# A change to a kernel

A Trainium2 kernel in raw Bass for eight cores. Each change is traced through the code before it is run; then its result is given, and at the end why.

## The inputs

From the reference program:

~~~python
D_MODEL = 1024
BATCH = 4
SEQ = 8192
DEPTH = 1
GLA_HEADS = 4
GLA_DV = D_MODEL // GLA_HEADS
GLA_DK = GLA_DV // 2
GLA_RANK = 16
GLA_TAU = 16.0
GLA_CHUNK = 64
SWA_HD = 64
SWA_HEADS = D_MODEL // SWA_HD
SWA_KV_HEADS = 2
SWA_WINDOW = 128
ROPE_DIM = SWA_HD // 4
ROPE_THETA = 500000.0
D_FF = 2816
CONV_W = 3
N_BRANCH = 2
LN_EPS = 1e-5
RMS_EPS = 1e-6
ALPHA = (2.0 * DEPTH) ** 0.25
BETA = (8.0 * DEPTH) ** -0.25
N_MOD = 6
SPLITS = (
    GLA_HEADS * GLA_DK,
    GLA_HEADS * GLA_DK,
    GLA_HEADS * GLA_DV,
    GLA_HEADS * GLA_DV,
    GLA_RANK,
    SWA_HEADS * SWA_HD,
    SWA_KV_HEADS * SWA_HD,
    SWA_KV_HEADS * SWA_HD,
    N_BRANCH * D_MODEL,
)
D_IN = sum(SPLITS)
SPLIT_POINTS = tuple(int(v) for v in np.cumsum(SPLITS)[:-1])
def setup_inputs(seed: int = 0) -> dict:
    key = jax.random.key(seed)
    ks = jax.random.split(key, 20)
    f32 = jnp.float32
    L, D = DEPTH, D_MODEL
    nrm = lambda k, shape, s: jax.random.normal(k, shape, f32) * s
    return {
        "x": nrm(ks[0], (BATCH, SEQ, D), 1.0),
        "c": nrm(ks[1], (BATCH, D), 1.0),
        "positions": jnp.broadcast_to(jnp.arange(SEQ, dtype=jnp.int32), (BATCH, SEQ)),
        "w_ada": nrm(ks[2], (L, D, N_MOD * D), 0.5 * D ** -0.5),
        "b_ada": nrm(ks[3], (L, N_MOD * D), 0.01),
        "w_in": nrm(ks[4], (L, D, D_IN), D ** -0.5),
        "gla_w_lr": nrm(ks[5], (L, GLA_RANK, GLA_HEADS * GLA_DK), GLA_RANK ** -0.5),
        "gla_b_lr": nrm(ks[6], (L, GLA_HEADS * GLA_DK), 0.01),
        "gla_norm_g": 1.0 + nrm(ks[7], (L, GLA_DV), 0.01),
        "swa_sinks": nrm(ks[8], (L, SWA_HEADS), 1.0),
        "w_o": nrm(ks[9], (L, D, D), BETA * D ** -0.5),
        "ln1_g": 1.0 + nrm(ks[10], (L, D), 0.01),
        "ln1_b": nrm(ks[11], (L, D), 0.01),
        "w_up": nrm(ks[12], (L, D, 2 * D_FF), D ** -0.5),
        "conv_w": nrm(ks[13], (L, CONV_W, 2 * D_FF), CONV_W ** -0.5),
        "conv_b": nrm(ks[14], (L, 2 * D_FF), 0.01),
        "w_down": nrm(ks[15], (L, D_FF, D), BETA * D_FF ** -0.5),
        "ln2_g": 1.0 + nrm(ks[16], (L, D), 0.01),
        "ln2_b": nrm(ks[17], (L, D), 0.01),
    }
~~~

## The kernel

This version passes the check below. Parts that the changes do not touch are left out, as marked.

~~~python
import numpy as np
from contextlib import ExitStack
import concourse.bass as bass
import concourse.mybir as mybir
from concourse.bass_utils import run_bass_kernel_spmd
F32 = mybir.dt.float32
BF16 = mybir.dt.bfloat16
I32 = mybir.dt.int32
AF = mybir.ActivationFunctionType
ALU = mybir.AluOpType
D = 1024
KC = 8
# ... lines 13 to 22 left out
NPRE = 31
NSUB = 33
NTILE = 8
GROUPS = [list(range(i, min(i + 4, NPRE))) for i in range(0, NPRE, 4)]
NG = len(GROUPS)
ROWS = {0: (0, 1, 2, 3), 1: (4, 5, 6, 7), 2: (8, 9, 10), 3: (11,)}
SBUF_BASE = 16512
SBUF_END = 229344
class Sig:
    def __init__(self, nc, st, name):
        self.sem = st.enter_context(nc.semaphore(name))
# ... lines 34 to 39 left out
    def landed(self, *event):
        self.n += 16
        self.value[event] = self.n
        return 16
    def of(self, *event):
        return self.value[event] if self.counted else 1
# ... lines 46 to 51 left out
class Region:
    def __init__(self, nc, start, end):
        self.nc, self.at, self.end = nc, start, end
    def put(self, name, shape, dt=F32):
        size = int(np.prod(shape[1:])) * (2 if dt == BF16 else 4)
        start = self.at
        self.at = (start + size + 31) // 32 * 32
        assert self.at <= self.end, (name, self.at, self.end)
        return self.nc.alloc_sbuf_tensor_at(name, list(shape), dt, offset=start)
# ... lines 61 to 84 left out
POOL_PRE = [("ln0", "b", 0), ("ln", "n", 0), ("ln", "n", 1), ("ln", "n", 2), ("ln", "n", 3), ("casts", "g", 0)]
def mix_steps(step):
    out = []
    for s in range(NSUB):
# ... lines 89 to 101 stand in the diff
POOL_STEP = [("kv", "s", 0), ("ln1", "w", 0), ("ln", "n", 0), ("qb", "s", 1), ("D", "s", 0), ("y", "t", 0), ("ga", "s", 1)]
PE_JOIN = {("v", 0, 0): [("GT", 0, 0)], ("v", 0, 1): [("GT", 0, 1)], ("qb", 0, 0): [("S", 0, 0), ("GT", 0, 2)], ("qb", 0, 1): [("S", 0, 1), ("GT", 0, 3)],
           ("D", 0, 0): [("S", 0, 2)], ("q", 0, 0): [("S", 0, 3)]}
ACT_JOIN = {("z", 0, 0): [("GT", 0, 0)], ("v", 0, 1): [("S", 0, 0)], ("qb", 0, 0): [("GT", 0, 2), ("S", 0, 1)], ("qb", 0, 1): [("S", 0, 2)],
# ... lines 106 to 110 left out
def joined(order, places):
    out = []
    for unit in order:
        out.append(unit)
# ... lines 115 to 124 stand in the diff
            ("sc", LAST, 3), ("o", LAST, 0), ("fst", 0, 1), ("pv", LAST, 0), ("fxT", 0, 1), ("fst", 0, 2), ("pt", LAST, 1), ("fst", 0, 3), ("fxT", 0, 3), ("pv", LAST, 1),
            ("fhalo", 0, 2), ("fedge", 0, 0), ("fup", 0, 0), ("fup", 0, 1), ("fup", 0, 2), ("wo", LAST, 0), ("wo", LAST, 1), ("ln1", LAST, 0), ("fup", 0, 3),
            ("fup", 0, 4)]
POOL_TURN = [("finit", 0, 0), ("fst", -1, 0), ("ln1", PREV, 0), ("fst", 0, 0), ("fst", 0, 1), ("fst", 0, 2), ("fst", 0, 3), ("y", LAST, 0), ("fup", 0, 0),
# ... lines 129 to 153 left out
def build():
# ... lines 155 to 185 left out
    with st:
        def sig(name):
            return Sig(nc, st, name)
# ... lines 189 to 198 left out
        ident_bf = Region(nc, ident_at, SBUF_END).put("ident_bf", [128, 128], BF16)
# ... lines 200 to 212 left out
        modcol = creg.put("modcol", [128, 2, KC])
# ... lines 214 to 217 left out
        kT = creg.put("kT", [128, 2, 128], BF16)
# ... lines 219 to 237 left out
        r2 = Region(nc, p2_at, c_start)
        zt = r2.put("zt", [128, 512])
        qtm_at = r2.at
        qtm = r2.put("qtm", [128, 16, 64], BF16)
        late_at = r2.at
        ln_bc = r2.put("ln_bc", [128, 2, D])
        P = r2.put("P", [128, 16, 128], BF16)
# ... lines 245 to 249 left out
        xn = r2.put("xn", [128, D], BF16)
        hT0 = r2.put("hT0", [128, KC, 128], BF16)
        E1 = r2.put("E1", [128, 512])
        E2 = r2.put("E2", [128, 512])
        hTs = [hT0, r2.put("hT1", [128, KC, 128], BF16)]
        acc_at = r2.at
# ... lines 256 to 261 stand in the diff
        Tm = r2.put("Tm", [128, 4, 256], BF16)
        AT = r2.put("AT", [128, 4, 128], BF16)
        kqT = r2.put("kqT", [128, 8, 128], BF16)
        va = [r2.put("va0", [128, D], BF16), va1]
        qT = r2.put("qT", [128, 8, 128], BF16)
        sq = r2.put("sq", [128, 256], BF16)
        r2.at += 512
        RA = r2.put("RA", [128, D], BF16)
        SB = r2.put("SB", [128, D], BF16)
# ... lines 271 to 274 left out
        tb_at = r2.at
        tb = r2.put("tb", [128, D])
        ktm = r2.put("ktm", [128, 128], BF16)
        ybf = Region(nc, p2_at, early_end).put("ybf", [128, D], BF16)
# ... lines 279 to 284 stand in the diff
        kTM = r0.put("kTM", [128, 4, 512], BF16)
        r1 = Region(nc, p2_at, early_end)
        pt_ = [r1.put("pt%d" % i, [128, 512]) for i in range(2)]
# ... lines 288 to 293 left out
        hTp = r1.put("hTp", [128, KC, 512], BF16)
        G = r1.put("G", [128, 4, D])
        sc1row = Region(nc, late_at, early_end).put("sc1row", [128, D])
        GT = Region(nc, late_at + 4096, early_end).put("GT", [128, 4, KC, 128], BF16)
# ... lines 298 to 301 left out
        al.at = p2_at + 2048
        posi = al.put("posi", [128, NSUB + 1], I32)
        al.at = p2_at + 4096
# ... lines 305 to 317 left out
        r3.at = early_end
# ... lines 319 to 322 left out
        h2T = r3.put("h2T", [128, KC, 512], BF16)
        assert r3.at == acc_at
        acc = [r3.put("acc%d" % i, [128, 512]) for i in range(5)]
# ... lines 326 to 329 left out
        r3.at = c_start
# ... lines 331 to 349 left out
        PE_MIX, ACT_MIX, DVE_MIX, POOL_MIX = (joined([("xT", 0, 0)] + mix_steps(step), places) for step, places in (
            (PE_STEP, PE_JOIN), (ACT_STEP, ACT_JOIN), (DVE_STEP, DVE_JOIN), (POOL_STEP, POOL_JOIN)))
# ... lines 352 to 359 left out
        for name, i, a in PE_MIX:
            if name == "fup":
                acc_uses += [("up", i, a, 0), ("up", i, a, 1)]
            elif name == "fdown":
                acc_uses += [("down", i, a)]
        aidx = {key: i for i, key in enumerate(acc_uses)}
# ... lines 366 to 371 stand in the diff
        d_x = [sig("d_x%d" % i) for i in range(4)]
        d_xo = [sig("d_xo%d" % i) for i in range(4)]
        d_stage = [sig("d_stage%d" % i) for i in range(2)]
        d_wup = [sig("d_wup%d" % i) for i in range(11)]
        d_wdn = [sig("d_wdn%d" % i) for i in range(3)]
        d_xa = [sig("d_xa%d" % i) for i in range(2)]
# ... lines 378 to 387 stand in the diff
                "cp", "m", "AT", "U", "ein", "qm", "km", "PT", "den", "tb", "tb2", "ya", "RA", "x", "h2T", "halo", "edge", "acc", "dn"))
        g_init, g_rstd, g_wo, g_ktm, g_qtm, g_T, g_RA, g_y, g_aff, g_init3, g_edge, g_f, g_out = (
            sig("g_" + n) for n in ("init", "rstd", "wo", "ktm", "qtm", "T", "RA", "y", "aff", "init3", "edge", "f", "out"))
# ... lines 391 to 405 left out
        def sync_program(sy):
            def const(s, dst, src):
                sy.dma_start(out=dst, in_=src).then_inc(s.sem, s.landed())
            def load_x(m):
                src = x_main[m * 128:(m + 1) * 128, :] if m >= 0 else x_pre[(m + NPRE) * 128:(m + NPRE + 1) * 128, :]
                if m >= 4:
                    sy.wait_ge(d_xo[xslot(m - 4)].sem, d_xo[xslot(m - 4)].of(m - 4))
                elif m - 4 >= -NPRE:
                    sy.wait_ge(a_xn.sem, a_xn.of(m - 4))
                sy.dma_start(out=xr[xslot(m)][:, :], in_=src).then_inc(d_x[xslot(m)].sem, d_x[xslot(m)].landed(m))
            def load_rowb(i):
                v, hh = ADA[i]
                sy.dma_start(out=rowb[i % 2][:, :], in_=b_ada_d[:, v * D + hh * 512:v * D + hh * 512 + 512]).then_inc(
                    d_rowb[i % 2].sem, d_rowb[i % 2].landed(i))
            def row(i):
                v, hh = ADA[i]
                sy.wait_ge(v_row.sem, v_row.of(i))
                sy.dma_start(out=s_rows[v:v + 1, hh * 512:hh * 512 + 512], in_=rowb[i % 2][:, :]).then_inc(
                    d_rowo[i % 2].sem, d_rowo[i % 2].landed(i))
                if i + 2 < 12:
                    sy.wait_ge(d_rowo[i % 2].sem, d_rowo[i % 2].of(i))
# ... lines 427 to 450 left out
            for i in range(2):
                sy.wait_ge(d_rowo[i].sem, d_rowo[i].of(10 + i))
            const(d_sh1, sh1row[:, :], s_rows[0:1, :].partition_broadcast(128))
            sy.wait_ge(v_kout.sem, v_kout.of(NG - 1, 3))
            const(d_sc1, sc1row[:, :], s_rows[1:2, :].partition_broadcast(128))
            sy.wait_ge(p_pre.sem, p_pre.of("GT", 3))
            sy.wait_ge(v_Gb.sem, v_Gb.of(3))
            const(d_gate1, gate1[:, :], s_rows[2:3, :].partition_broadcast(128))
            for kc in range(KC):
                if kc >= 2:
                    sy.wait_ge(g_wo.sem, g_wo.of(kc - 2))
                sy.dma_start(out=stage[kc % 2][:, :], in_=w_o_d[kc * 128:(kc + 1) * 128, :]).then_inc(d_stage[kc % 2].sem, d_stage[kc % 2].landed(kc))
            sy.wait_ge(p_pre.sem, p_pre.of("S", 3))
            for i in range(2):
                sy.dma_start(out=ln_bc[:, i, :], in_=ln_rows_d[i:i + 1, :].partition_broadcast(128)).then_inc(d_lnbc.sem, d_lnbc.landed(i))
            def store_x1(t):
                sy.wait_ge(g_aff.sem, g_aff.of(t))
                sy.dma_start(out=s_x1[t * 128:(t + 1) * 128, :], in_=xr[xslot(t)][:, :]).then_inc(d_xo[xslot(t)].sem, d_xo[xslot(t)].landed(t))
            def load_up(j0, j1):
                for j in range(j0, j1):
                    key = up_key[j]
                    sy.wait_ge(p_mix.sem, p_mix.of(key[0], LAST, key[1]))
                    sy.dma_start(out=w_up[j][:, :, :], in_=s_up.rearrange("(k p) c -> p k c", p=128)[:, :, j * 512:(j + 1) * 512]).then_inc(
                        d_wup[j].sem, d_wup[j].landed())
            def load_down(i):
                k0, k1 = ((0, 8), (8, 16), (16, 22))[i]
                sy.dma_start(out=w_down[:, k0:k1, :], in_=s_down.rearrange("(k p) c -> p k c", p=128)[:, k0:k1, :]).then_inc(d_wdn[i].sem, d_wdn[i].landed())
            def load_xa(i, s):
                k = lidx3[("ln", i, s)]
                if k >= 2:
                    sy.wait_ge(a_xn.sem, a_xn.of(*ln3s[k - 2][1:]))
                r0 = 128 + i * 512 + s * 128 if i >= 0 else 0
                if k < 2:
                    t = (NSUB - 4, NSUB - 3)[k]
                    sy.wait_ge(d_xo[xslot(t)].sem, d_xo[xslot(t)].of(t))
                sy.wait_ge(d_xo[xslot(r0 // 128)].sem, d_xo[xslot(r0 // 128)].of(r0 // 128))
                sy.dma_start(out=xas[k % 2][:, :], in_=s_x1[r0:r0 + 128, :]).then_inc(d_xa[k % 2].sem, d_xa[k % 2].landed(i, s))
            def load_xb(i, s):
                k = 4 * i + s
                if k >= 2:
                    u = k - 2
                    sy.wait_ge(d_out[k % 2].sem, d_out[k % 2].of(u // 4, u % 4))
                else:
                    t = (LAST, PREV)[k]
# ... lines 495 to 506 stand in the diff
            load_xa(0, 0)
            sy.wait_ge(v_ropeq.sem, v_ropeq.of(LAST, 1))
            sy.wait_ge(p_mix.sem, p_mix.of("z", LAST))
            with nc.allow_non_contiguous_dma("1024 values"):
                for v in range(2):
                    sy.dma_start(out=mod3[:, v, :], in_=cols(s_rows[3 + v:4 + v, :])).then_inc(d_mod3.sem, d_mod3.landed(v))
            for n, (dst, src) in enumerate(((cw[:, :, :], cw_col_d.rearrange("p (a b) -> p a b", a=3)), (cb[:, :], cb_col_d[:, :]), (flag3[:, :], flag_d[:, :]))):
                sy.dma_start(out=dst, in_=src).then_inc(d_c3.sem, d_c3.landed(n))
# ... lines 515 to 521 left out
            sy.wait_ge(d_cast_down.sem, d_cast_down.of(10))
            sy.wait_ge(p_mix.sem, p_mix.of("wo", LAST, 1))
# ... lines 524 to 527 left out
            for n, (dst, src) in enumerate(((gate2[:, :], s_rows[5:6, :].partition_broadcast(128)), (ln3[:, 0, :], ln_rows_d[2:3, :].partition_broadcast(128)),
                                            (ln3[:, 1, :], ln_rows_d[3:4, :].partition_broadcast(128)))):
                sy.dma_start(out=dst, in_=src).then_inc(d_late.sem, d_late.landed(n))
# ... lines 531 to 534 left out
            for name, i, a in FFN:
# ... lines 536 to 539 left out
                elif name == "fb":
                    sy.wait_ge(g_out.sem, g_out.of(i, a))
                    k = 4 * i + a
                    sy.dma_start(out=out_d[k * 128:(k + 1) * 128, :], in_=xbs[k % 2][:, :]).then_inc(d_out[k % 2].sem, d_out[k % 2].landed(i, a))
                    if k + 2 < 4 * NTILE:
                        load_xb((k + 2) // 4, (k + 2) % 4)
            for k in (4 * NTILE - 2, 4 * NTILE - 1):
                sy.wait_ge(d_out[k % 2].sem, d_out[k % 2].of(k // 4, k % 4))
        def tensor_program(te):
            rings = {"a": (0, 1, 2, 3), "k": (4, 5, 6, 7), "proj": (1, 2, 3), "up": (0, 1, 2, 3), "down": (4, 5), "xt": (6, 7)}
            turn, freed = {}, {}
            def take(ring, use, s, *event):
                if type(ring) is int:
                    b = ring
                else:
                    i = turn.get(ring, 0)
                    turn[ring] = i + 1
                    b = rings[ring][i % len(rings[ring])]
                if b in freed:
                    s0, event0 = freed[b]
                    te.wait_ge(s0.sem, s0.of(*event0))
                freed[b] = (s, event)
                bank_of[use] = b
                return banks[b]
            def done(m, s, *event):
                m.then_inc(s.sem, s.up(*event))
# ... lines 566 to 571 left out
            def pre_xT(g, i):
                n = len(GROUPS[g])
                bkb = take("a", ("pxT", g, i), a_hTp if i % 2 == 0 else v_hTp, g, i)[:, :].bitcast(BF16)
                if i == 0:
                    te.wait_ge(a_xn.sem, a_xn.of(GROUPS[g][-1] - NPRE))
# ... lines 577 to 581 left out
            def pre_lra(g, a):
# ... lines 583 to 586 left out
                te.wait_ge(a_hTp.sem, a_hTp.of(g, 2))
# ... lines 588 to 591 left out
            def pre_z(g, h):
                W = 128 * len(GROUPS[g])
                bk = take("a", ("pz", g, h), v_ls, g, h)
                if h == 0:
                    te.wait_ge(a_lraP.sem, a_lraP.of(g))
# ... lines 597 to 615 left out
            def pre_G(g, i):
# ... lines 617 to 619 left out
                te.wait_ge(a_kTM.sem, a_kTM.of(g, 1))
# ... lines 621 to 629 left out
            def GT_(g, h):
# ... lines 631 to 635 left out
            def S_(g, h):
# ... lines 637 to 656 left out
            def xT(n, a):
                te.wait_ge(a_xn.sem, a_xn.of(n))
# ... lines 659 to 666 left out
            def proj(use, s, rhs, s0, *event, ring="proj"):
                bk = take(ring, use, s0, *event)
                for kc in range(KC):
                    m = te.matmul(bk[:, 0:rhs.shape[2]], lhsT=hTs[s % 2][:, kc, :], rhs=rhs[:, kc, :], start=(kc == 0), stop=(kc == KC - 1))
                done(m, p_mix, *use)
            def have_w(s, key):
                if s == 0:
# ... lines 674 to 680 stand in the diff
                done(m, p_mix, "lra", s)
            def kv(s, a):
                proj(("kv", s), s, w_sm[:, :, 16:272], v_ropek, s, ring=0)
            def z(s, a):
                bk = take("proj", ("z", s), v_ls, s)
                te.wait_ge(a_lra.sem, a_lra.of(s))
# ... lines 687 to 690 left out
            def qb(s, j):
# ... lines 692 to 701 left out
            def ga(s, j):
                have_w(s, ("ga", j))
                proj(("ga", s, j), s, w512[("ga", j)], a_RA, s, j)
            def gb(s, j):
                have_w(s, ("gb", j))
                proj(("gb", s, j), s, w512[("gb", j)], a_SB, s, j)
            def D_(s, a):
                bk = take("proj", ("D", s), a_E, s)
                te.wait_ge(v_ls.sem, v_ls.of(s))
                done(te.matmul(bk[:, :], lhsT=tri, rhs=zt[:, :], start=True, stop=True), p_mix, "D", s, 0)
                bk = take(0, ("Lc", s), v_ein, s)
# ... lines 713 to 730 stand in the diff
                for i in range(2):
                    bk = take(4 + i, ("U", t, i), v_U, t, 2 * i + 1)
                    for h in (2 * i, 2 * i + 1):
                        m = te.matmul(bk[:, (h % 2) * 256:(h % 2) * 256 + 256], lhsT=km[:, h * 128:(h + 1) * 128],
                                      rhs=va[t % 2][:, h * 256:(h + 1) * 256], start=True, stop=True)
                    done(m, p_mix, "U", t, i)
            def o_(t, a):
                te.wait_ge(v_AT.sem, v_AT.of(t))
                te.wait_ge(g_T.sem, g_T.of(t))
                for i in range(2):
                    bk = take(6 + i, ("o", t, i), v_ya, t, 2 * i + 1)
# ... lines 742 to 753 stand in the diff
                        rows_ = slice(g * 64, g * 64 + 64)
                        m = te.matmul(bks[g][:, i * 256:(i + 1) * 256], lhsT=qT[rows_, 2 * u + i, :], rhs=kT[rows_, :, :].rearrange("p a k -> p (a k)"),
                                      start=True, stop=True)
                done(m, p_mix, "sc", t, u)
            def pt(t, i):
                bkb = take(4, ("pt", t, i), v_PT, t, i)[:, :].bitcast(BF16)
                te.wait_ge(a_P.sem, a_P.of(t, 2 * i + 1))
# ... lines 761 to 763 left out
            def pv(t, i):
# ... lines 765 to 769 left out
                for j in range(8):
                    g, r = j // 4, j % 4
                    at = (g * 3 + r) * 65 if r < 3 else (g * 2 + i) * 65
                    oap = (own if r < 3 else shared)[:, at:at + 65]
                    te.matmul(oap, lhsT=PTc[:, j, :], rhs=vb[:, vslot(t), g, :], start=True, stop=False)
# ... lines 775 to 787 stand in the diff
            def y(t, a):
                bkb = take(4, ("y", t), a_yT, t)[:, :].bitcast(BF16)
                te.wait_ge(g_y.sem, g_y.of(t))
# ... lines 791 to 793 left out
            def wo(t, j):
                bk = take("proj", ("wo", t, j), v_x, t, j)
                te.wait_ge(a_yT.sem, a_yT.of(t))
# ... lines 797 to 808 left out
            def xT3(i, s):
                bkb = take("xt" if i > 0 else "proj", ("xT3", i, s), *((a_h2T, i, s) if s % 2 == 0 else (v_h2T, i, s)))[:, :].bitcast(BF16)
                te.wait_ge(a_xn.sem, a_xn.of(i, s))
# ... lines 812 to 814 left out
            def halo_(i, piece):
                bk = take(0, ("halo",), v_halo) if piece == 0 else banks[bank_of[("halo",)]]
                if piece == 0:
                    te.wait_ge(a_h2T.sem, a_h2T.of(-1, 0))
# ... lines 819 to 825 left out
            def up(i, p):
                if p == 0:
                    te.wait_ge(a_h2T.sem, a_h2T.of(i, 2))
# ... lines 829 to 836 left out
            def down(i, g):
                s, half = g // 2, g % 2
                bk = take("down", ("down", i, g), v_dn, i, g, "psum")
                for kk in range(22):
                    if i == 0 and g == 0 and kk in (0, 8, 16):
                        te.wait_ge(d_wdn[kk // 8].sem, d_wdn[kk // 8].of())
                    if g == 0:
                        te.wait_ge(g_f.sem, g_f.of(i, kk))
# ... lines 845 to 851 stand in the diff
                if name in units:
                    units[name](s, a)
        def scalar_program(ac):
            def full(s, use, *event):
                ac.wait_ge(s.sem, s.of(*event))
                return banks[bank_of[use]]
            def after(s, *event):
                ac.wait_ge(s.sem, s.of(*event))
            def act(out, in_, func, s, *event, **kw):
                ac.activation(out=out, in_=in_, func=func, **kw).then_inc(s.sem, s.up(*event))
# ... lines 862 to 871 left out
            def trig(g, a):
# ... lines 873 to 920 left out
            def GT_(g, h):
                bkb = full(p_pre, ("GT", h), "GT", h)[:, :].bitcast(BF16).rearrange("p (k f) -> p k f", k=KC)
                act(GT[:, h, :, :], bkb, AF.Copy, a_GT, h)
            def S_(g, h):
                bk = full(p_pre, ("S", h), "S", h)
                act(U[:, h, :], bk[:, 0:256], AF.Copy, a_U, h)
            def kv(s, a):
# ... lines 928 to 935 left out
                act(ktm[:, :].rearrange("p (g d) -> p g d", g=2)[:, :, 16:64], bk[:, 0:128].rearrange("p (g d) -> p g d", g=2)[:, :, 16:64],
                    AF.Copy, a_kv, s)
            def ln0(g, a):
                ln(0, 0)
# ... lines 940 to 947 stand in the diff
            def xT(n, a):
# ... lines 949 to 956 stand in the diff
            def lra(s, a):
                bk = full(p_mix, ("lra", s), "lra", s)
                if s:
# ... lines 960 to 970 left out
            def v(s, j):
                bk = full(p_mix, ("v", s, j), "v", s, j)
                if s >= 2 and j == 0:
                    after(p_mix, "o", s - 2, 1)
# ... lines 975 to 985 stand in the diff
                    after(p_mix, "pt", t - 1, 1)
                cs = kslot(t)
                for g in range(2):
                    view = banks[bank_of[("sc", t, u, g)]][:, :].rearrange("p (i s k) -> p i s k", i=2, s=2)
# ... lines 990 to 992 left out
                if u == 3:
                    after(v_m, t, "e")
                    act(esum[:, :], esum[:, :], AF.Exp, a_es, t)
# ... lines 996 to 1002 stand in the diff
            def D_(s, a):
                bk = full(p_mix, ("D", s), "D", s, 0)
                if s:
# ... lines 1006 to 1012 left out
            def o_(t, a):
# ... lines 1014 to 1031 left out
            def ga(s, j):
# ... lines 1033 to 1035 left out
                act(RA[:, j * 512:(j + 1) * 512], bk[:, :], AF.Tanh, a_RA, s, j, scale=0.5)
            def gb(s, j):
                bk = full(p_mix, ("gb", s, j), "gb", s, j)
                if s and j == 0:
# ... lines 1040 to 1056 stand in the diff
                after(g_rstd, ("ln1", t))
                act(xr[xslot(t)][:, :], xr[xslot(t)][:, :], AF.Identity, a_norm, t, scale=rn[:, par, 1:2], bias=rn[:, par, 2:3])
            run_units = {"ln": pre_ln, "trig": trig, "xT": pre_xT, "lra": pre_lra, "z": pre_z, "w": pre_k, "kT": pre_kT, "ln0": ln0}
            for name, g, a in ACT_RUN:
# ... lines 1061 to 1099 left out
            def gelu(i, p):
# ... lines 1101 to 1103 left out
            def up(i, p):
                for e in range(2):
# ... lines 1106 to 1113 left out
                    act(a[:, :], bk[:, :], AF.Identity, a_acc, i, p, e, scale=cw[:, 2, c:c + 1], bias=cb[:, c:c + 1])
                if p:
                    gelu(i, p - 1)
# ... lines 1117 to 1123 stand in the diff
                if name in units:
                    units[name](s, a)
        def vector_program(ve):
            def full(s, use, *event):
                ve.wait_ge(s.sem, s.of(*event))
                return banks[bank_of[use]]
            def after(s, *event):
                ve.wait_ge(s.sem, s.of(*event))
            def done(m, s, *event):
                m.then_inc(s.sem, s.up(*event))
# ... lines 1134 to 1183 left out
                done(ve.tensor_scalar(out=modcol[:, 1, :], in0=modcol[:, 1, :], scalar1=1.0, scalar2=None, op0=ALU.add), v_one, "col")
            def norm(key, x, st_, mv_, index, keys):
# ... lines 1186 to 1258 left out
            def GT_(g, h):
# ... lines 1260 to 1268 left out
            def kv(s, a):
# ... lines 1270 to 1277 left out
                done(rotate(bk[:, 0:128], 2, 0, s, "k"), v_ropek, s)
            def ln0(g, a):
                ln(0, 0)
            def ln(n, a):
# ... lines 1282 to 1292 stand in the diff
                                          scalar2=modcol[:, 0, kc:kc + 1], op0=ALU.mult, op1=ALU.add), v_hT, *((n,) if c == 3 else (n, c)))
            def z(s, a):
                after(a_z, s, "ln")
                bk = banks[bank_of[("z", s)]]
                done(ve.scalar_tensor_tensor(out=zt[:, :], in0=bk[:, :], scalar=0.0, in1=zt[:, :], op0=ALU.min, op1=ALU.subtract), v_ls, s)
            def sc(t, u):
# ... lines 1299 to 1320 left out
            def A_(t, a):
# ... lines 1322 to 1341 left out
            def qb(s, j):
# ... lines 1343 to 1346 left out
            def D_(s, a):
# ... lines 1348 to 1355 left out
                after(v_ein, s, "in")
                done(ve.tensor_copy(out=ll[:, :], in_=l2[:, :, 1]), v_ein, s)
            def q(s, a):
# ... lines 1359 to 1365 stand in the diff
                after(a_E, s)
                if s:
                    after(p_mix, "U", s - 1, 1)
                done(ve.tensor_tensor(out=km[:, :], in0=bk[:, :], in1=E2[:, :], op=ALU.mult), v_km, s)
            def o_(t, a):
# ... lines 1371 to 1410 left out
            def ga(s, j):
# ... lines 1412 to 1415 left out
            def wo(t, j):
# ... lines 1417 to 1419 left out
            def ln1(t, a):
# ... lines 1421 to 1500 left out
            units = {"Gb": Gb_, "GT": GT_, "ln": ln, "xT": xT, "kv": kv, "z": z, "sc": sc, "A": A_, "U": U_, "qb": qb, "D": D_, "q": q, "k": k, "o": o_, "pt": pt, "pv": pv,
# ... lines 1502 to 1506 left out
        def pool_program(po):
            def after(s, *event):
                po.wait_ge(s.sem, s.of(*event))
            def done(m, s, *event):
                m.then_inc(s.sem, s.up(*event))
            def cast(dst, c0, n, s):
                po.dma_start(out=dst[:, :, :], in_=w_in_d.rearrange("(k p) c -> p k c", p=128)[:, :, c0:c0 + n]).then_inc(s.sem, s.landed())
            def slab(i):
                v, hh = ADA[i]
                po.dma_start(out=w512[slab_key[i]][:, :, :], in_=w_ada_d.rearrange("(k p) c -> p k c", p=128)[:, :, v * D + hh * 512:v * D + hh * 512 + 512]
                             ).then_inc(d_w[slab_key[i]].sem, d_w[slab_key[i]].landed("ada", i))
# ... lines 1518 to 1592 left out
                rstd(("ln", n), mv, rn, eps_ln, mhalf, nidx, norms, used(("ln", n)))
            def kv(s, a):
                rope_k(s)
            def qb(s, j):
# ... lines 1597 to 1603 stand in the diff
                    done(po.tensor_tensor(out=qtm[:, :, 8:16], in0=rt1[:, :, 1, :], in1=rt2[:, :, 0, :], op=ALU.add), g_qtm, s)
            def T_(s, a):
                after(a_e, s)
                if s:
# ... lines 1608 to 1617 left out
            def ga(s, j):
# ... lines 1619 to 1628 left out
            def ln1(t, a):
# ... lines 1630 to 1637 left out
            def wo(zero, kc):
# ... lines 1639 to 1680 left out
            units = {"wo": wo, "ln": ln, "kv": kv, "qb": qb, "D": T_, "ga": ga, "y": y, "ln1": ln1,
# ... lines 1682 to 1684 left out
            for name, s, a in POOL_MIX:
                if name in units:
                    units[name](s, a)
                if name == "ln1" and s < len(casts):
                    dst, src, sg = casts[s]
                    po.dma_start(out=dst, in_=src).then_inc(sg.sem, sg.landed(s if s < 8 else s - 8))
# ... lines 1691 to 1713 left out
def host_inputs(x, c, positions, w_ada, b_ada, w_in, gla_w_lr, gla_b_lr, gla_norm_g, swa_sinks,
# ... lines 1715 to 1718 left out
    qa, ka, va, ra, lra, qb, kb, vb, gates = np.split(w_in, sp, axis=1)
    qb = np.concatenate([np.concatenate([qb[:, 64 * h:64 * h + 64], qb[:, 64 * (h + 8):64 * (h + 8) + 64]], axis=1) for h in range(8)], axis=1)
# ... lines 1721 to 1754 left out
def kernel(x, c, positions, w_ada, b_ada, w_in, gla_w_lr, gla_b_lr, gla_norm_g, swa_sinks,
           w_o, ln1_g, ln1_b, w_up, conv_w, conv_b, w_down, ln2_g, ln2_b):
    B, S, _ = x.shape
# ... lines 1758 to 1768 left out
~~~

## The check

Each version is built for the chip and then run in the instruction-level simulator with its race detector on. The run must end, and the outputs must be finite and agree with the reference within bounds. A version can fail by a data race, a semaphore race, a deadlock, NaN or inf, wrong values, a read of memory that it has not written, or a refusal by the build. The simulator fills memory that was never written with NaN and refuses most reads of bytes that still belong to an earlier tile. The race detector takes semaphore waits and drains, with what follows from them, as order. Queue order serves between TensorE's matmuls and transposes, except in the row-tile case below; on another engine it does not order a compute instruction's write after an earlier compute instruction's read, whatever the distance. It also counts as data races, when nothing orders them, two engines on one PSUM bank and 32-partition quadrant, reads included; two matmuls from different row tiles of one tiling mode into one bank and quadrant; and two Pool instructions in which different Q7 cores both read or both write the same 16 partitions, the cores being counted from each operand's start partition. A wait on an engine's compute instruction covers its earlier compute instructions. Most reads of SBUF or PSUM bytes last written under another tensor's name are refused, padding included.

## Change 1, to the kernel above

~~~diff
--- before.py
+++ after.py
@@ -89,13 +89,13 @@
         runs = {"s": s, "t": s - 1, "w": s - 2, "n": s + 1}
         out += [(name, runs[run], a) for name, run, a in step if 0 <= runs[run] < NSUB]
     return out
-PE_STEP = [("kqT", "t", 0), ("lra", "s", 0), ("sc", "t", 0), ("wo", "w", 0), ("kv", "s", 0), ("A", "t", 0), ("wo", "w", 1), ("U", "t", 0), ("sc", "t", 1),
+PE_STEP = [("lra", "s", 0), ("sc", "t", 0), ("wo", "w", 0), ("kv", "s", 0), ("A", "t", 0), ("wo", "w", 1), ("U", "t", 0), ("sc", "t", 1),
            ("v", "s", 0), ("z", "s", 0), ("v", "s", 1), ("sc", "t", 2), ("o", "t", 0), ("qb", "s", 0), ("qb", "s", 1), ("pt", "t", 0), ("D", "s", 0),
            ("sc", "t", 3), ("q", "s", 0), ("k", "s", 0), ("pv", "t", 0), ("r", "s", 0), ("pt", "t", 1), ("r", "s", 1), ("pv", "t", 1), ("swaT", "s", 0),
-           ("ga", "s", 0), ("ga", "s", 1), ("xT", "n", 0), ("gb", "s", 0), ("gb", "s", 1), ("y", "t", 0)]
-ACT_STEP = [("kqT", "t", 0), ("lra", "s", 0), ("sc", "t", 0), ("kv", "s", 0), ("v", "s", 0), ("sc", "t", 1), ("z", "s", 0), ("v", "s", 1), ("ln1", "w", 0),
+           ("ga", "s", 0), ("ga", "s", 1), ("gb", "s", 0), ("gb", "s", 1), ("y", "t", 0)]
+ACT_STEP = [("lra", "s", 0), ("sc", "t", 0), ("kv", "s", 0), ("v", "s", 0), ("sc", "t", 1), ("z", "s", 0), ("v", "s", 1), ("ln1", "w", 0),
             ("sc", "t", 2), ("qb", "s", 0), ("qb", "s", 1), ("o", "t", 0), ("D", "s", 0), ("sc", "t", 3), ("ln", "n", 0), ("r", "s", 0), ("r", "s", 1),
-            ("swaT", "s", 0), ("ga", "s", 0), ("ga", "s", 1), ("xT", "n", 0), ("gb", "s", 0), ("gb", "s", 1), ("y", "t", 0)]
+            ("swaT", "s", 0), ("ga", "s", 0), ("ga", "s", 1), ("gb", "s", 0), ("gb", "s", 1), ("y", "t", 0)]
 DVE_STEP = [("sc", "t", 0), ("wo", "w", 0), ("kv", "s", 0), ("A", "t", 0), ("wo", "w", 1), ("sc", "t", 1), ("U", "t", 0), ("ln1", "w", 0), ("sc", "t", 2),
             ("z", "s", 0), ("ln", "n", 0), ("qb", "s", 0), ("pt", "t", 0), ("qb", "s", 1), ("D", "s", 0), ("sc", "t", 3), ("o", "t", 0), ("q", "s", 0),
             ("k", "s", 0), ("pv", "t", 0), ("pt", "t", 1), ("pv", "t", 1), ("xT", "n", 0), ("ga", "s", 1)]
@@ -115,10 +115,10 @@
         out += places.get(unit, ())
     return out
 LAST, PREV = NSUB - 1, NSUB - 2
-PE_TURN = [("kqT", LAST, 0), ("sc", LAST, 0), ("wo", PREV, 0), ("A", LAST, 0), ("wo", PREV, 1), ("sc", LAST, 1), ("fxT", -1, 0), ("sc", LAST, 2), ("o", LAST, 0), ("fhalo", 0, 0),
+PE_TURN = [("sc", LAST, 0), ("wo", PREV, 0), ("A", LAST, 0), ("wo", PREV, 1), ("sc", LAST, 1), ("fxT", -1, 0), ("sc", LAST, 2), ("o", LAST, 0), ("fhalo", 0, 0),
            ("fxT", 0, 0), ("pt", LAST, 0), ("fhalo", 0, 1), ("sc", LAST, 3), ("fxT", 0, 1), ("pv", LAST, 0), ("fxT", 0, 2), ("fhalo", 0, 2), ("pt", LAST, 1),
            ("fxT", 0, 3), ("pv", LAST, 1), ("fup", 0, 0), ("fup", 0, 1), ("y", LAST, 0), ("fup", 0, 2), ("wo", LAST, 0), ("wo", LAST, 1), ("fup", 0, 3), ("fup", 0, 4)]
-ACT_TURN = [("kqT", LAST, 0), ("sc", LAST, 0), ("fln", -1, 0), ("sc", LAST, 1), ("ln1", PREV, 0), ("fln", 0, 0), ("sc", LAST, 2), ("fxT", -1, 0), ("o", LAST, 0),
+ACT_TURN = [("sc", LAST, 0), ("fln", -1, 0), ("sc", LAST, 1), ("ln1", PREV, 0), ("fln", 0, 0), ("sc", LAST, 2), ("fxT", -1, 0), ("o", LAST, 0),
             ("fxT", 0, 0), ("sc", LAST, 3), ("fln", 0, 1), ("fln", 0, 2), ("fxT", 0, 2), ("fln", 0, 3), ("fup", 0, 0), ("fup", 0, 1), ("y", LAST, 0),
             ("fup", 0, 2), ("fup", 0, 3), ("ln1", LAST, 0), ("fup", 0, 4)]
 DVE_TURN = [("fst", -1, 0), ("sc", LAST, 0), ("wo", PREV, 0), ("A", LAST, 0), ("wo", PREV, 1), ("sc", LAST, 1), ("ln1", PREV, 0), ("fmod", 0, 0), ("fst", 0, 0), ("sc", LAST, 2), ("pt", LAST, 0),
@@ -256,6 +256,7 @@
         va1 = r2.put("va1", [128, D], BF16)
         sil = r2.put("sil", [128, D], BF16)
         U = r2.put("U", [128, 4, 256])
+        qm_at = r2.at
         qm = r2.put("qm", [128, 512], BF16)
         km = r2.put("km", [128, 512], BF16)
         fbuf_at = r2.at
@@ -279,6 +280,7 @@
         yT = Region(nc, qtm_at, early_end).put("yT", [128, KC, 128], BF16)
         gate1 = Region(nc, gate1_at, c_start).put("gate1", [128, D])
         stage = [ya, tb]
+        qk = Region(nc, qm_at, fbuf_at).put("qk", [128, 1024], BF16)
         r0 = Region(nc, w_o_at, w_o_at + 16384)
         rowb = [r0.put("rowb%d" % i, [1, 512]) for i in range(2)]
         lraP = r0.put("lraP", [17, 512])
@@ -366,6 +368,7 @@
         d_cst, d_cb, d_flag, d_ccol, d_wlr, d_gn, d_sink, d_pos, d_sc1, d_sh1, d_bcol, d_lnbc, d_gate1, d_wsm, d_c3, d_late, d_mod3, d_cast_up, d_cast_down = (
             sig("d_" + n) for n in ("cst", "cb", "flag", "ccol", "wlr", "gn", "sink", "pos", "sc1", "sh1", "bcol", "lnbc", "gate1", "wsm", "c3", "late", "mod3",
                                     "cast_up", "cast_down"))
+        d_xT, d_kq, d_qT = sig("d_xT"), sig("d_kq"), sig("d_qT")
         d_rowb = [sig("d_rowb%d" % i) for i in range(2)]
         d_rowo = [sig("d_rowo%d" % i) for i in range(2)]
         d_w = {key: sig("d_w_%s%d" % key) for key in w512}
@@ -378,10 +381,10 @@
         d_xb = [sig("d_xb%d" % i) for i in range(2)]
         d_out = [sig("d_out%d" % i) for i in range(2)]
         p_pre, p_mix, p_ffn = sig("p_pre"), sig("p_mix"), sig("p_ffn")
-        a_silc, a_trig, a_xn, a_hTp, a_lraP, a_z, a_w, a_kTM, a_GT, a_U, a_hT, a_lra, a_v, a_kv, a_qtm, a_kqT, a_P, a_es, a_E, a_e, a_sq, \
-            a_rms, a_qT, a_kT, a_sil, a_RA, a_SB, a_yT, a_h2T, a_halo, a_acc, a_gelu, a_norm = (
-            sig("a_" + n) for n in ("silc", "trig", "xn", "hTp", "lraP", "z", "w", "kTM", "GT", "U", "hT", "lra", "v", "kv", "qtm", "kqT", "P",
-                "es", "E", "e", "sq", "rms", "qT", "kT", "sil", "RA", "SB", "yT", "h2T", "halo", "acc", "gelu", "norm"))
+        a_silc, a_trig, a_xn, a_hTp, a_lraP, a_z, a_w, a_kTM, a_GT, a_U, a_hT, a_lra, a_v, a_kv, a_qtm, a_P, a_es, a_E, a_e, a_sq, \
+            a_rms, a_kT, a_sil, a_RA, a_SB, a_yT, a_h2T, a_halo, a_acc, a_gelu, a_norm = (
+            sig("a_" + n) for n in ("silc", "trig", "xn", "hTp", "lraP", "z", "w", "kTM", "GT", "U", "hT", "lra", "v", "kv", "qtm", "P",
+                "es", "E", "e", "sq", "rms", "kT", "sil", "RA", "SB", "yT", "h2T", "halo", "acc", "gelu", "norm"))
         v_c, v_sc, v_ang, v_row, v_one, v_stat, v_hTp, v_ls, v_scan, v_tot, v_kout, v_s0, v_G, v_Gb, v_GT, v_hT, v_ropek, v_ropeq, v_cp, v_m, v_AT, v_U, \
             v_ein, v_qm, v_km, v_PT, v_den, v_tb, v_tb2, v_ya, v_RA, v_x, v_h2T, v_halo, v_edge, v_acc, v_dn = (
             sig("v_" + n) for n in ("c", "sc", "ang", "row", "one", "stat", "hTp", "ls", "scan", "tot", "kout", "s0", "G", "Gb", "GT", "hT", "ropek", "ropeq",
@@ -495,12 +498,35 @@
                     sy.wait_ge(d_xo[xslot(t)].sem, d_xo[xslot(t)].of(t))
                 r0 = 128 + k * 128
                 sy.dma_start(out=xbs[k % 2][:, :], in_=s_x1[r0:r0 + 128, :]).then_inc(d_xb[k % 2].sem, d_xb[k % 2].landed(i, s))
-            for s in range(2, NSUB):
+            def turn_q(s):
+                sy.wait_ge(g_qtm.sem, g_qtm.of(s))
+                sy.wait_ge(a_qtm.sem, a_qtm.of(s, 1))
+                if s:
+                    sy.wait_ge(p_mix.sem, p_mix.of("sc", s - 1, 3))
+                sy.dma_start_transpose(out=qT[:, :, :], in_=qtm[:, :, :].rearrange("p a d -> p (a d)")).then_inc(d_qT.sem, d_qT.landed(s))
+            def turn_x(n):
+                sy.wait_ge(a_xn.sem, a_xn.of(n))
+                if n >= 2:
+                    sy.wait_ge(p_mix.sem, p_mix.of("gb", n - 2, 1))
+                else:
+                    sy.wait_ge(p_pre.sem, p_pre.of("G", NG - 1, 7))
+                sy.dma_start_transpose(out=hTs[n % 2][:, :, :], in_=xn[:, :]).then_inc(d_xT.sem, d_xT.landed(n))
+            def turn_qk(t):
+                sy.wait_ge(v_km.sem, v_km.of(t))
+                if t:
+                    sy.wait_ge(p_mix.sem, p_mix.of("o", t - 1, 1))
+                sy.dma_start_transpose(out=kqT[:, :, :], in_=qk[:, :]).then_inc(d_kq.sem, d_kq.landed(t))
+            for s in range(NSUB):
                 if s == LAST:
                     sy.wait_ge(d_cast_up.sem, d_cast_up.of(7))
                     load_up(0, 3)
-                store_x1(s - 2)
-                if s + 2 < NSUB:
+                if s >= 2:
+                    store_x1(s - 2)
+                turn_q(s)
+                if s + 1 < NSUB:
+                    turn_x(s + 1)
+                turn_qk(s)
+                if s >= 2 and s + 2 < NSUB:
                     load_x(s + 2)
             load_up(3, 5)
             load_xa(-1, 0)
@@ -674,7 +700,8 @@
                     te.wait_ge(d_w[key].sem, d_w[key].of())
             def lra(s, a):
                 bk = take(0, ("lra", s), a_lra, s)
-                te.wait_ge(a_hT.sem, a_hT.of(s))
+                if s == 0:
+                    te.wait_ge(a_hT.sem, a_hT.of(s))
                 te.wait_ge(v_hT.sem, v_hT.of(s))
                 for kc in range(KC):
                     m = te.matmul(bk[0:16, 0:128], lhsT=w_sm[:, kc, 0:16], rhs=hTs[s % 2][:, kc, :], start=(kc == 0), stop=(kc == KC - 1))
@@ -713,18 +740,11 @@
                 for h in range(4):
                     m = te.matmul(bk[:, 2 * h:2 * h + 2], lhsT=zt[:, h * 128:(h + 1) * 128], rhs=selc, start=True, stop=True)
                 done(m, p_mix, "D", s, 1)
-            def kqT_(t, a):
-                bkb = take(6, ("kqT", t), a_kqT, t)[:, :].bitcast(BF16)
-                te.wait_ge(v_km.sem, v_km.of(t))
-                for i in range(8):
-                    src = (km if i < 4 else qm)[:, (i % 4) * 128:(i % 4 + 1) * 128]
-                    m = te.transpose(bkb[:, i * 128:(i + 1) * 128], src, ident_bf[:, :])
-                done(m, p_mix, "kqT", t)
             def A_(t, a):
                 bk = take(7, ("A", t), v_AT, t)
-                te.wait_ge(a_kqT.sem, a_kqT.of(t))
+                te.wait_ge(d_kq.sem, d_kq.of(t))
                 for h in range(4):
-                    m = te.matmul(bk[:, h * 128:(h + 1) * 128], lhsT=kqT[:, h, :], rhs=kqT[:, 4 + h, :], start=True, stop=True)
+                    m = te.matmul(bk[:, h * 128:(h + 1) * 128], lhsT=kqT[:, 4 + h, :], rhs=kqT[:, h, :], start=True, stop=True)
                 done(m, p_mix, "A", t)
             def U_(t, a):
                 te.wait_ge(a_v.sem, a_v.of(t, 1))
@@ -742,12 +762,12 @@
                     for h in (2 * i, 2 * i + 1):
                         oap = bk[:, (h % 2) * 256:(h % 2) * 256 + 256]
                         te.matmul(oap, lhsT=AT[:, h, :], rhs=va[t % 2][:, h * 256:(h + 1) * 256], start=True, stop=False)
-                        m = te.matmul(oap, lhsT=kqT[:, 4 + h, :], rhs=Tm[:, h, :], start=False, stop=True)
+                        m = te.matmul(oap, lhsT=kqT[:, h, :], rhs=Tm[:, h, :], start=False, stop=True)
                     done(m, p_mix, "o", t, i)
             def sc(t, u):
                 bks = [take((6 if u == 1 else 4) + g, ("sc", t, u, g), a_P, t, u) for g in range(2)]
                 if u == 0:
-                    te.wait_ge(a_qT.sem, a_qT.of(t))
+                    te.wait_ge(d_qT.sem, d_qT.of(t))
                     te.wait_ge(a_kT.sem, a_kT.of(t))
                 for i in range(2):
                     for g in range(2):
@@ -775,13 +795,6 @@
                     m = te.matmul(oap, lhsT=PTp[:, j, :], rhs=vb[:, vslot(t - 1), g, :], start=False, stop=True)
                 done(m, p_mix, "pv", t, i)
             def swaT(s, a):
-                if s >= 0:
-                    bkb = take(6, ("qT", s), a_qT, s)[:, :].bitcast(BF16)
-                    te.wait_ge(g_qtm.sem, g_qtm.of(s))
-                    te.wait_ge(a_qtm.sem, a_qtm.of(s, 1))
-                    for c in range(8):
-                        m = te.transpose(bkb[:, c * 128:(c + 1) * 128], qtm[:, 2 * c:2 * c + 2, :].rearrange("p a d -> p (a d)"), ident_bf[:, :])
-                    done(m, p_mix, "qT", s)
                 bkb = take(0, ("kT", s), a_kT, s)[:, :].bitcast(BF16)
                 te.wait_ge(g_ktm.sem, g_ktm.of(s))
                 done(te.transpose(bkb[:, 0:128], ktm[:, :], ident_bf[:, :]), p_mix, "kT", s)
@@ -845,7 +858,7 @@
                     m = te.matmul(bk[:, :], lhsT=fbuf[:, kk, s * 128:(s + 1) * 128], rhs=w_down[:, kk, half * 512:(half + 1) * 512],
                                   start=(kk == 0), stop=(kk == 21))
                 done(m, p_ffn, "down", i, g)
-            units = {"GT": GT_, "S": S_, "xT": xT, "lra": lra, "kv": kv, "z": z, "v": v, "qb": qb, "q": q, "k": k, "r": r, "ga": ga, "gb": gb, "D": D_, "kqT": kqT_, "A": A_,
+            units = {"GT": GT_, "S": S_, "xT": xT, "lra": lra, "kv": kv, "z": z, "v": v, "qb": qb, "q": q, "k": k, "r": r, "ga": ga, "gb": gb, "D": D_, "A": A_,
                      "U": U_, "o": o_, "sc": sc, "pt": pt, "pv": pv, "swaT": swaT, "y": y, "wo": wo,
                      "fxT": xT3, "fhalo": halo_, "fup": up, "fdown": down}
             for name, s, a in PE_MIX[1:]:
@@ -940,8 +953,10 @@
             def ln(n, a):
                 par = nidx[("ln", n)] % 8
                 after(g_rstd, ("ln", n))
-                if n:
-                    after(p_mix, "xT", n - 1, 1)
+                if n > 1:
+                    after(d_xT, n - 1)
+                elif n:
+                    after(p_mix, "xT", 0, 1)
                 else:
                     after(p_pre, "G", NG - 2, 7)
                 act(xn[:, :], xr[xslot(n)][:, :], AF.Identity, a_xn, n, scale=rn[:, par, 1:2], bias=rn[:, par, 2:3])
@@ -949,8 +964,6 @@
                 bkb = full(p_mix, ("xT", n, 0), "xT", n, 0)[:, :].bitcast(BF16)
                 if n == 0:
                     after(v_one, "col")
-                if n >= 2:
-                    after(p_mix, "gb", n - 2, 1)
                 for kc in range(4):
                     act(hTs[n % 2][:, kc, :], bkb[:, kc * 128:(kc + 1) * 128], AF.Identity, a_hT, *((n,) if kc == 3 else (n, kc)),
                         scale=modcol[:, 1, kc:kc + 1], bias=modcol[:, 0, kc:kc + 1])
@@ -975,11 +988,6 @@
                 elif s == 0 and j == 0:
                     after(p_pre, "GT", 0)
                 act(va[s % 2][:, j * 512:(j + 1) * 512], bk[:, :], AF.Copy, a_v, s, j)
-            def kqT_(t, a):
-                bkb = full(p_mix, ("kqT", t), "kqT", t)[:, :].bitcast(BF16).rearrange("p (i t) -> p i t", i=8)
-                if t:
-                    after(p_mix, "o", t - 1, 1)
-                act(kqT[:, :, :], bkb, AF.Copy, a_kqT, t)
             def sc(t, u):
                 after(v_m, t, u)
                 if t and u == 0:
@@ -996,7 +1004,7 @@
             def qb(s, j):
                 bk = full(p_mix, ("qb", s, j), "qb", s, j)
                 if s and j == 0:
-                    after(p_mix, "qT", s - 1)
+                    after(d_qT, s - 1)
                 if s >= 2 and j == 0:
                     after(p_mix, "wo", s - 2, 1)
                 act(qtm[:, 8 * j:8 * j + 8, 16:64], bk[:, :].rearrange("p (h d) -> p h d", d=64)[:, :, 16:64], AF.Copy, a_qtm, s, j)
@@ -1040,17 +1048,14 @@
                     after(v_tb2, s - 1)
                 act(SB[:, j * 512:(j + 1) * 512], bk[:, :], AF.Tanh, a_SB, s, j, scale=0.5)
             def swaT(s, a):
-                if s >= 0:
-                    bkb = full(p_mix, ("qT", s), "qT", s)[:, :].bitcast(BF16).rearrange("p (c t) -> p c t", c=8)
-                    if s:
-                        after(p_mix, "sc", s - 1, 3)
-                    act(qT[:, :, :], bkb, AF.Copy, a_qT, s)
                 bkb = full(p_mix, ("kT", s), "kT", s)[:, :].bitcast(BF16)
                 if s >= 1:
                     after(p_mix, "sc", s - 1, 3)
                 act(kT[:, kslot(s), :], bkb[:, 0:128], AF.Copy, a_kT, s)
             def y(t, a):
                 bkb = full(p_mix, ("y", t), "y", t)[:, :].bitcast(BF16).rearrange("p (k t) -> p k t", k=KC)
+                if t + 1 < NSUB:
+                    after(d_qT, t + 1)
                 act(yT[:, :, :], bkb, AF.Copy, a_yT, t)
             def ln1(t, a):
                 par = nidx[("ln1", t)] % 8
@@ -1117,7 +1122,7 @@
             def out(i, s):
                 x = xbs[(4 * i + s) % 2]
                 norm3(("out", i, s), x[:, :], x[:, :], a_norm, i, s)
-            units = {"GT": GT_, "S": S_, "ln": ln, "xT": xT, "lra": lra, "kv": kv, "z": z, "v": v, "kqT": kqT_, "sc": sc, "qb": qb, "D": D_, "o": o_, "r": r, "ga": ga, "gb": gb,
+            units = {"GT": GT_, "S": S_, "ln": ln, "xT": xT, "lra": lra, "kv": kv, "z": z, "v": v, "sc": sc, "qb": qb, "D": D_, "o": o_, "r": r, "ga": ga, "gb": gb,
                      "swaT": swaT, "y": y, "ln1": ln1,
                      "fln": ln3_, "fxT": xT3, "fup": up, "flast": gelu, "fnorm": out}
             for name, s, a in ACT_MIX:
@@ -1282,11 +1287,14 @@
                 after(d_x[xslot(n)], n)
                 norm(("ln", n), xr[xslot(n)], stats, mv, nidx, norms)
             def xT(n, a):
+                if n:
+                    after(d_xT, n)
+                    for kc in range(KC):
+                        done(ve.tensor_scalar(out=hTs[n % 2][:, kc, :], in0=hTs[n % 2][:, kc, :], scalar1=modcol[:, 1, kc:kc + 1],
+                                              scalar2=modcol[:, 0, kc:kc + 1], op0=ALU.mult, op1=ALU.add), v_hT, *((n,) if kc == KC - 1 else (n, kc)))
+                    return
                 bkb = full(p_mix, ("xT", n, 1), "xT", n, 1)[:, :].bitcast(BF16)
-                if n >= 2:
-                    after(p_mix, "gb", n - 2, 1)
-                if n == 0:
-                    after(v_one, "col")
+                after(v_one, "col")
                 for c in range(4):
                     kc = 4 + c
                     done(ve.tensor_scalar(out=hTs[n % 2][:, kc, :], in0=bkb[:, c * 128:(c + 1) * 128], scalar1=modcol[:, 1, kc:kc + 1],
@@ -1359,7 +1367,7 @@
                 bk = full(p_mix, ("q", s, 0), "q", s, 0)
                 after(a_E, s, 1)
                 if s:
-                    after(p_mix, "kqT", s - 1)
+                    after(d_kq, s - 1)
                 done(ve.scalar_tensor_tensor(out=qm[:, :], in0=bk[:, :], scalar=float(QSCALE), in1=E1[:, :], op0=ALU.mult, op1=ALU.mult), v_qm, s)
             def k(s, a):
                 bk = full(p_mix, ("k", s, 0), "k", s, 0)
@@ -1597,7 +1605,7 @@
                 if j == 1:
                     after(v_ropeq, s, 1)
                     if s:
-                        after(p_mix, "qT", s - 1)
+                        after(d_qT, s - 1)
                     if s >= 2:
                         after(p_mix, "wo", s - 2, 1)
                     po.tensor_tensor(out=qtm[:, :, 0:8], in0=rt1[:, :, 0, :], in1=rt2[:, :, 1, :], op=ALU.subtract)
~~~

### Trace

1. Hunks in the diff's order.
- Step lists: `kqT` leaves PE_STEP and ACT_STEP; `("xT", "n", 0)` leaves both. DVE keeps `xT`. PE_TURN and ACT_TURN lose `("kqT", LAST, 0)`.
- Layout: `qm_at` is recorded before `qm`; a new tensor `qk` [128, 1024] BF16 is placed at `qm_at`, bounded by `fbuf_at`.
- Semaphores: `d_xT`, `d_kq`, `d_qT` are added; `a_kqT`, `a_qT` go.
- Sync: `turn_q`, `turn_x`, `turn_qk` are DMA transposes from SP into `qT`, `hTs[n % 2]`, `kqT`; the loop now starts at s = 0.
- PE: `lra` waits `a_hT` only at s = 0; `kqT_` is removed; `A_` and `o_` swap halves of `kqT`; `sc` waits `d_qT`; `swaT` loses its q part. Bank 6 loses two users.
- ACT: `ln` waits `d_xT`; `qb` waits `d_qT`; `y` gains a wait on `d_qT(t + 1)`; `kqT_` and the `qT` copy go.
- DVE: `xT` for n > 0 scales `hTs` in place; `q` waits `d_kq`.
- Pool: `qb` waits `d_qT`.

2. Step lists and PE order. Token tile 0 keeps the PE transpose with `a_hT` and half of `v_hT`. For n = 1..32 only DVE's `xT` remains, from `("xT", "n", 0)` in DVE_STEP. `lra(s)` for s ≥ 1 waits `v_hT.of(s)`, whose event `(n,)` is recorded at kc = KC − 1 = 7, the last of eight instructions. The wait covers all eight slices.

3. Size of `qk`. `qm` takes 512 × 2 = 1024 bytes, `km` the same, both multiples of 32, and `fbuf_at` is recorded straight after `km`. `qk` needs 1024 × 2 = 2048 bytes: exactly `qm` then `km`. The region's assert holds with equality, so no space is added.

4. Do the halves land where `A_` and `o_` look? Columns 0..511 of `qk` are `qm`, 512..1023 are `km`. Transposed in 128-column blocks, blocks 0..3 are q and 4..7 are k. `A_` now takes `lhsT=kqT[:, 4 + h, :]` (k) and `rhs=kqT[:, h, :]` (q); formerly k sat at h because `(km if i < 4 else qm)`. `o_` takes `kqT[:, h, :]` (q). The swap agrees with the layout.

5. Under which name are the bytes of `qk` written before they are read? The writers at s = 0 are `ve.scalar_tensor_tensor(out=qm[:, :], ...)` in `q` and `ve.tensor_tensor(out=km[:, :], ...)` in `k`. Neither is changed to write `qk`. `qk` is a separate allocation: `Region(nc, qm_at, fbuf_at).put("qk", [128, 1024], BF16)` calls `alloc_sbuf_tensor_at` with the name "qk". No printed line writes it, and `build` mentions it only in the layout line and in `turn_qk`. Then `turn_qk(0)` waits `v_km.of(0)` and issues `sy.dma_start_transpose(out=kqT[:, :, :], in_=qk[:, :])`. All 2048 bytes per partition were last written under "qm" and "km" and are read as "qk". The check refuses most reads of bytes last written under another tensor's name. The semaphore wait gives time order but does not change the owner. The refusal is met on the first trip.

6. Is that trip reached? SP at s = 0: `turn_q(0)` waits `g_qtm(0)` and `a_qtm(0, 1)`, both from `qb` of step 0, which needs `hTs[0]` from the PE path. `turn_x(1)` waits `a_xn(1)` from ACT's `ln` in step 0, which waits `p_mix ("xT", 0, 1)`, and the last pre-phase G. Tile 1 of `x` is loaded in lines left out; the old loop's first `load_x` was also at s = 2, loading tile 4, so tiles 0 to 3 are loaded earlier. `turn_qk(0)` then waits `v_km(0)`; DVE's `k(0)` stands before its `xT(1)` and waits no transpose at s = 0. So the read is reached unless an unrelated stop precedes it.

7. A cycle later? At a middle trip s = 10, SP waits in turn on `g_aff(8)`, `qb` of step 10, `sc(9, 3)`, `a_xn(11)`, `gb(9, 1)`, `v_km(10)`. `A(9)` in step 10 needs `d_kq(9)` and `sc(9, 0)` needs `d_qT(9)`, both issued in trip 9. `lra(11)` needs `turn_x(11)` of trip 10. At s = 32 there is no `turn_x`, and ACT's `y(31)` waits `d_qT(32)`, issued before PE's tail needs `yT(31)`. `load_up(0, 3)` precedes `turn_q(32)`, but the projections of tile 32 need only trip 31's transposes and `hTs`. No cycle shows.

8. Write-after-read on the moved buffers. `kqT` is overwritten after `o(t − 1, 1)`, which follows `A(t − 1)` on PE. `qT` after `sc(s − 1, 3)`, the last score matmul. `hTs` after `gb(n − 2, 1)`, PE's last projection of that tile. `qm` is rewritten after `d_kq(s − 1)`; `km` follows on DVE with `U(s − 1, 1)` as well, and DVE has already waited `d_kq`. `xn` after `d_xT(n − 1)`. `qtm`, which `yT` partly overlays, is protected by `after(d_qT, t + 1)` in `y`. Each removed PE-event wait has a DMA-event replacement on these lines.

9. Semaphore and transpose-stream question: could two transposes from one queue meet one wait? Each kind has its own semaphore, and each next one of a kind waits for events that follow the earlier count, for instance `turn_qk(t)` behind `o(t − 1, 1)` behind `d_kq(t − 1)`. All transposes issue from SP, and of two transposes in flight the Trainium skill's DMA page restricts only those from different streams. The same page asks for HWDGE, SBUF destination, 2-byte dtype, partition counts in multiples of 16 and 32-byte alignment: 128 partitions, BF16, and starts rounded to 32 by `put` satisfy it. The 3-D output's acceptance by the builder is not printed.

10. Reads of `qtm`, `xn` and `hTs` by the other two transposes and by DVE use the names under which they are written, so step 5's problem is confined to `qk`. FFN lines that may name the old `xT` events of `p_mix` are left out.

11. Weighing: the ordering looks complete, and the arithmetic layout agrees. The certain fault is the first `turn_qk`, which reads through `qk` bytes owned by `qm` and `km`, on every schedule. A builder refusal of the transposing access pattern is the remaining rival but has no printed support. The forecast is a refused read of another tensor's bytes.

Verdict before the run: it reads memory that it has not written, or goes out of bounds (chance of passing: 6 in 100).

### Result

The version read memory that it had not written, or went out of bounds.

~~~text
RuntimeError: Attempt to read data for sbuf tensor qk_125 (id: 88) accessed memory that's potentially conflicting with
  - qm_107 (line 60, 
~~~

## Trying a fix

Step 5 found it: `qk_125` (id 88) is the source of `turn_qk`, and `qm_107` owns bytes it reads; line 60 is the `return` of `put`, after which the message is cut. A repair can have writers and transpose share one tensor, covering `qm` and `km` alike.

~~~diff
--- before.py
+++ after.py
@@ -257,7 +257,7 @@
         sil = r2.put("sil", [128, D], BF16)
         U = r2.put("U", [128, 4, 256])
-        qm_at = r2.at
-        qm = r2.put("qm", [128, 512], BF16)
-        km = r2.put("km", [128, 512], BF16)
+        qk = r2.put("qk", [128, 1024], BF16)
+        qm = qk[:, 0:512]
+        km = qk[:, 512:1024]
         fbuf_at = r2.at
         Tm = r2.put("Tm", [128, 4, 256], BF16)
@@ -281,5 +281,4 @@
         gate1 = Region(nc, gate1_at, c_start).put("gate1", [128, D])
         stage = [ya, tb]
-        qk = Region(nc, qm_at, fbuf_at).put("qk", [128, 1024], BF16)
         r0 = Region(nc, w_o_at, w_o_at + 16384)
         rowb = [r0.put("rowb%d" % i, [1, 512]) for i in range(2)]
~~~

`qm` and `km` become slices of the single tensor `qk`, so DVE's products and PE's reads in `U_` use the owner that `turn_qk` reads. The 2048 bytes and `fbuf_at` stay where they were. The slices are sliced again, as other views in the kernel are. What remains open is what the refusal hid: the layout of the 3-D transpose output, and order against left-out users. The waits in steps 7 and 8 look complete, so passing is more likely than not. Chance of passing: 66 in 100.

The patched version passed the check.

The pass confirms that one tensor `qk` with slices `qm` and `km` ends the refusal, and that the builder takes the 3-D transpose outputs. The bytes, addresses, transposes and waits are as before, so the patch only quiets the check and gives up nothing of the change. No other printed place needs it. The patched version was not run on a chip. The two hunks were not tested apart, and they belong together.

## Why change 1 failed

The check's rule decides the case: most reads of bytes last written under another tensor's name are refused, this DMA transpose's among them, and a semaphore wait does not change the name. Before the change, the PE transposes took each half under its own name, `(km if i < 4 else qm)`, so writer and reader agreed.

Only the checker objects: the address and the 2048 bytes stay the same, and `v_km(t)` follows `v_qm(t)` on the vector engine, a wait that by the check covers the earlier instruction. On the chip: not run.

The trace in hindsight. Step 5 decided it.

Step 8 is loose: "Each removed PE-event wait has a DMA-event replacement on these lines" is false. The `gb(n − 2, 1)` wait moved into `turn_x`, and the `o(t − 1, 1)` and `sc(s − 1, 3)` waits moved into `turn_qk` and `turn_q`; all three remain PE events. The same step says that `yT` "partly overlays" `qtm`, which is also false: `yT` starts at `qtm_at`, and both take 2048 bytes per partition (8 × 128 × 2 and 16 × 64 × 2), so it covers `qtm` exactly. Step 7's list of SP's waits in trip 10 is incomplete: `turn_qk(10)` also waits `o(9, 1)` after `v_km(10)`, and `load_x(12)` waits `d_xo` for tile 8.

Steps 6, 7 and 10 leaned on left-out lines, as step 6 says of `load_x`. Step 9's doubt about the builder taking the 3-D outputs is settled by the patched version, which keeps them; so are the ordering and cycle doubts of steps 7 and 8, for the simulator.

To carry over. When a change places a new tensor over existing ones and reads through it, by DMA or by an engine, check under which name each byte was last written before that read; slices of one tensor keep a single name.
